# A change to a kernel

A Trainium2 kernel in Tile. Each change is traced through the code before it is run; then its result is given, and at the end why.

## The inputs

From the reference program:

~~~python
D_MODEL = 1024
BATCH = 1
SEQ = 512
DEPTH = 1
GRID_W = 64
HEAD_DIM = 64
A_HEADS = D_MODEL // (2 * HEAD_DIM)
A_KV_HEADS = A_HEADS // 4
A_WINDOW = 128
A_BLOCK = 128
B_HEADS = D_MODEL // (2 * HEAD_DIM)
B_KH_MAX = 8
B_KW = 16
D_FF = 4 * D_MODEL
EPS = 1e-6
A_WIDTH = A_HEADS * HEAD_DIM
A_KV_WIDTH = A_KV_HEADS * HEAD_DIM
B_WIDTH = B_HEADS * HEAD_DIM
IN_WIDTH = A_WIDTH + 2 * A_KV_WIDTH + 3 * B_WIDTH + 2 * D_MODEL
DEPTH_2 = 2
N_Q_HEADS = 8
N_KV_HEADS = 2
GQA_GROUP = N_Q_HEADS // N_KV_HEADS
ATTN_WIDTH = N_Q_HEADS * HEAD_DIM
KV_WIDTH = N_KV_HEADS * HEAD_DIM
N_CONV_GROUPS = 8
CONV_WIDTH = N_CONV_GROUPS * HEAD_DIM
MIX_WIDTH = ATTN_WIDTH + CONV_WIDTH
CONV_K = 3
WINDOW = 128
BLOCK = 128
D_FF_2 = 2816
NORM_EPS = 1e-6
Q_END = ATTN_WIDTH
K_END = Q_END + KV_WIDTH
V_END = K_END + KV_WIDTH
CB_END = V_END + CONV_WIDTH
CC_END = CB_END + CONV_WIDTH
CH_END = CC_END + CONV_WIDTH
IN_WIDTH_2 = CH_END
_drawn_inputs = setup_inputs
def setup_inputs(seed=0):
    out = dict(first_inputs(seed))
    for name, value in second_inputs(seed + 1).items():
        if name != "x":
            out[name + "_2"] = value
    return out
def setup_inputs(seed=0):
    import zlib
    import numpy as np
    out = dict(_drawn_inputs(seed))
    spreads = {}
    factors = {'norm_mix': 5.75,
     'b_gate': 21.407,
     'sink': 8.0,
     'rpb': 4.143,
     'attn_sink_2': 3.43,
     'norm_mlp': 6.297}
    for name, (base, spread) in spreads.items():
        noise = np.random.default_rng([zlib.crc32(name.encode()), seed]).standard_normal(out[name].shape)
        drawn = base * np.exp(spread * noise) if base else spread * noise
        out[name] = __import__('jax').numpy.asarray(drawn.astype(out[name].dtype))
    for name, factor in factors.items():
        out[name] = (out[name] * factor).astype(out[name].dtype)
    return out
~~~

## The kernel

This version passes the check below. Parts that the changes do not touch are left out, as marked.

~~~python
from contextlib import ExitStack
import numpy as np
import concourse.bass as bass
import concourse.tile as tile
from concourse import mybir
from concourse._compat import with_exitstack
F32 = mybir.dt.float32
F32R = mybir.dt.float32r
AF = mybir.ActivationFunctionType
ALU = mybir.AluOpType
PSUM = bass.MemoryType.PSUM
P = 128
S = 512
H = S // 2
D = 1024
KC = D // P
# ... lines 17 to 19 left out
QS = HD ** -0.5
UNIT = 1024
RAW_BUFS = 5
# ... lines 23 to 28 stand in the diff
VEC = {v: i for i, v in enumerate(VEC_NAMES)}
V_BG = 8 * len(VEC_NAMES)
V_CV = V_BG + 16
V_N = V_CV + 24
PRODUCTS = (1, 2, 6, 7, 5, 4, 3)
# ... lines 34 to 47 left out
    return [list(range(e - n, e)) for e, n in zip(ends, sizes)]
SLICES1 = cut([4, 4, 6, 6, 6, 6])
SLICES2 = cut([4, 6, 6, 6])
# ... lines 51 to 60 stand in the diff
        places, done = 3 * len(ps), 0
        for i, p in enumerate(ps):
            for j, group in enumerate(((1, 2), (6, 7), (5, 4))):
                steps += [("P", p, k) for k in group]
                upto = len(atoms) * (3 * i + j + 1) // places
                steps += atoms[done:upto]
                done = upto
            steps.append(("P", p, 3))
    s = len(slices) - 1
    steps += [("D", s, 0, 0), ("D", s, 1, 0)]
    for n in range(KC):
        steps += [("D", s, n, 1)] + ([("D", s, n + 2, 0)] if n + 2 < KC else [])
    return steps
def pairs1(ms):
    return [ms[i] for i in range(0, len(ms), 2)]
def pairs2(ms):
# ... lines 77 to 82 left out
def weight_plan():
    rows = np.arange(D)
# ... lines 85 to 87 left out
    def tile_(key, arr, layer, r, c, parts=(0, 1)):
        blocks[key] = (arr, layer, r, [c])
        items.extend((key, p) for p in parts)
    for key in MIX1_HEAD + FILL_AB + GB_ORDER:
# ... lines 92 to 94 left out
        elif kind == "qa":
# ... lines 96 to 102 left out
        for step in ffn_order(slices, pairs):
# ... lines 104 to 112 left out
    for l in range(2):
        for f in ("ffn1", "ffn2"):
# ... lines 115 to 122 left out
            for n in range(KC):
                tile_((l, "wo", n), "w_out_2", l, np.concatenate([attn_rows, 512 + half]), _block(0, n))
    units, where = [], {}
    for key, _ in items:
        if key in where:
            continue
        arr, layer, r, cols = blocks[key]
        if arr is None:
            where[key] = [(len(units), 0), (len(units) + 1, 0)]
            units += [[(name, layer, r, c)] for name, c in cols]
        else:
            w = len(r)
            last = units[-1] if units else None
            if last and not pair_unit(last, blocks) and sum(len(b[2]) for b in last) + w <= UNIT:
                where[key] = [(len(units) - 1, sum(len(b[2]) for b in last))]
                last.append((arr, layer, r, cols[0]))
            else:
                where[key] = [(len(units), 0)]
                units.append([(arr, layer, r, cols[0])])
# ... lines 142 to 150 left out
def mask_b():
    out = np.zeros((P, 2, 48), np.float32)
    for v, i in enumerate((0, 3)):
# ... lines 154 to 158 left out
    return out.reshape(P, 2 * 48)
@with_exitstack
def two_blocks(ctx, tc, plan, xT, wstream, vecs, sinks, rpb_g, dists, masks, outT):
# ... lines 162 to 167 stand in the diff
    at_p = ctx.enter_context(tc.tile_pool(name="at", bufs=3))
    sm_p = ctx.enter_context(tc.tile_pool(name="sm", bufs=3))
    acc_p = ctx.enter_context(tc.tile_pool(name="acc", bufs=3, space=PSUM))
    y_p = ctx.enter_context(tc.tile_pool(name="yp", bufs=1, space=PSUM))
    sp_p = ctx.enter_context(tc.tile_pool(name="sp", bufs=2, space=PSUM))
# ... lines 173 to 182 stand in the diff
    ident = cst.tile([P, P], F32, name="ident")
    ones = cst.tile([P, P], F32, name="ones")
    onec = cst.tile([P, 1], F32, name="onec")
    dummy = cst.tile([P, 1], F32, name="dummy")
    epst = cst.tile([P, 1], F32, name="epst")
    dst = cst.tile([P, 640], F32, name="dst")
    msk = cst.tile([P, 2, 48, 1], F32, name="msk")
    snk = cst.tile([P, 3, 8], F32, name="snk")
    nsnk = cst.tile([P, 3, 8], F32, name="nsnk")
    hbg = cst.tile([P, 16], F32, name="hbg")
# ... lines 193 to 198 stand in the diff
        assert len(got) == n, "no free slot"
        for i in got:
# ... lines 201 to 208 stand in the diff
    xl = [slot[2 * n + 1] for n in range(KC)]
    xop = list(zip(xh, xl))
    xs = []
    for i in range(4):
        s = slot[7 * i:7 * i + 7]
        lo, hi = slice(0, H), slice(H, S)
        xs.append({"b11": (s[0][:, lo], s[1][:, lo]), "t1": (s[0][:, hi], s[1][:, hi]),
# ... lines 216 to 218 left out
    st = {"unit": 0, "split": 0, "next": 0, "off": 0}
    raw, ready, live, sums_of, uses, combined = {}, {}, set(), {}, {}, set()
    for key, _ in items:
        for u, _ in where[key]:
            uses[u] = uses.get(u, 0) + 1
    def load_unit():
        u = st["unit"]
        if u >= len(units):
            return
        st["unit"] += 1
        w = sum(len(b[2]) for b in units[u])
        r = raw_p.tile([P, UNIT], F32, tag="raw", name=f"raw{u}")
        src = wstream[st["off"]: st["off"] + P * w].rearrange("(p f) -> p f", p=P)
        st["off"] += P * w
        nc.sync.dma_start(r[:, :w], src)
        raw[u] = r
    def parts_of(key, part):
        nk = len(blocks[key][2]) // P
        h = nk // 2
        return (0, h) if part == 0 else (h, nk)
    def combine(idx):
        if idx >= len(items) or idx in combined:
            return
        combined.add(idx)
        key, part = items[idx]
        if key[1:2] == ("P",) and part in (6, 7, 3):
            ra, rb = raw[where[key][0][0]], raw[where[key][1][0]]
            a11, a12, a21, a22 = ra[:, :S], ra[:, S:], rb[:, :S], rb[:, S:]
# ... lines 247 to 252 left out
    def split_item(idx):
        key, part = items[idx]
# ... lines 255 to 275 left out
        for u, _ in where[key]:
            uses[u] -= 1
            if uses[u] == 0:
                raw.pop(u)
                freed.append(u)
        while freed and min(freed) == st["oldest"]:
            freed.remove(st["oldest"])
            st["oldest"] += 1
            load_unit()
    freed = []
    st["oldest"] = 0
    def split_to(idx):
        oldest = min(live) if live else st["next"]
        idx = min(idx, oldest + RING - 1, len(items) - 1)
        while st["split"] <= idx:
            split_item(st["split"])
            st["split"] += 1
    def item(key, part, ahead=None):
        idx = st["next"]
        assert items[idx] == (key, part), (items[idx], (key, part))
        live.add(idx)
        split_to(idx + (AHEAD if ahead is None else ahead))
        st["next"] += 1
        return idx
    def done(idx):
        live.discard(idx)
        ready.pop(idx)
    class hid_of:
        def __init__(self, hid, ms):
            self.hid, self.ms = hid, ms
        def __len__(self):
            return len(self.ms)
        def __getitem__(self, k):
            return pair_of(self.hid[self.ms[k]])
    class Tile:
        def __init__(self, key, opnd, pool=None):
# ... lines 312 to 318 stand in the diff
            for kc in order:
                part = 0 if kc < parts_of(self.key, 0)[1] else 1
                for p in range(part + 1):
                    if p not in self.got:
                        self.fetch(p)
                h, lo = ready[self.got[part]]
                k0, k1 = parts_of(self.key, part)
                c = slice((kc - k0) * P, (kc - k0) * P + P)
                hx, lx = self.opnd[kc]
                self.n += 1
                end = self.n == len(self.opnd)
                nc.tensor.matmul(self.ps, h[:, c], hx, start=(self.n == 1), stop=False)
                nc.tensor.matmul(self.ps, h[:, c], lx, start=False, stop=False)
                nc.tensor.matmul(self.ps, lo[:, c], hx, start=False, stop=end)
                self.left[part] -= 1
                if self.left[part] == 0:
                    done(self.got[part])
        def mm_part(self, part):
            k0, k1 = parts_of(self.key, part)
            self.mm(range(k0, k1))
    deferred, evacs, spaced = [], [], []
    def flush():
        todo, deferred[:] = deferred[:], []
        for f in todo:
# ... lines 343 to 354 stand in the diff
        def one():
            held["t"] = Tile(key, opnd)
            held["t"].mm_part(0)
        def two():
# ... lines 359 to 365 stand in the diff
        t0 = Tile(keys[0], opnd)
        t0.mm(order[:n_e])
        t1 = Tile(keys[1], opnd)
        t1.mm(order[:n_e])
        if n_e:
            t0.mm(order[n_e:])
            t1.mm(order[n_e:])
        else:
            for t in (t0, t1):
                t.fetch(0)
                t.fetch(1)
            for kc in order:
                t0.mm([kc])
                t1.mm([kc])
        if after:
            second = after()
            t2 = Tile(keys[2], opnd)
            t2.mm(order[:3])
            second()
            evs[0](t0.ps)
            evs[1](t1.ps)
            t2.mm(order[3:])
            evs[2](t2.ps)
        else:
            evs[0](t0.ps)
            evs[1](t1.ps)
    def ft(name):
        return ft_p.tile([P, S], F32, tag="ft", name=name)
    def big(tag, name):
        return at_p.tile([P, 768], F32, tag=tag, name=name)
    def split_act(src, hi, lo):
        nc.scalar.copy(hi, src)
        nc.vector.tensor_tensor(lo, src, hi.bitcast(F32), ALU.subtract)
    def bank(name, wide=False):
        t = sp_p.tile([P, 1024], F32, tag="sp", name=name)
        return t if wide else t[:, :512]
# ... lines 402 to 420 stand in the diff
        add = squares(n, sqa, "a", adder=adder)
        nc.scalar.activation(xh[n], x[n], AF.Copy, scale=g)
# ... lines 423 to 429 stand in the diff
        g = gcols[:, n:n + 1]
        d = xs[n % 4]
# ... lines 432 to 438 stand in the diff
            u = ft(f"b11_{n}")
            nc.scalar.activation(u[:, lo], x[n][:, lo], AF.Copy, scale=g)
            nc.vector.scalar_tensor_tensor(t[:, lo], x[n][:, hi], g, u[:, lo], ALU.mult, ALU.subtract)
            nc.scalar.copy(s[0][:, lo], u[:, lo])
            nc.scalar.activation(t[:, hi], x[n][:, hi], AF.Copy, scale=g)
            nc.vector.tensor_tensor(s[1][:, lo], u[:, lo], s[0][:, lo].bitcast(F32), ALU.subtract)
            nc.scalar.copy(s[0][:, hi], t[:, lo])
            add = square()
            nc.vector.tensor_tensor(s[1][:, hi], t[:, lo], s[0][:, hi].bitcast(F32), ALU.subtract)
        else:
            t = ft(f"t23_{n}")
            u = ft(f"t4_{n}")
            nc.scalar.activation(s[2], x[n], AF.Copy, scale=g)
            nc.vector.scalar_tensor_tensor(t.rearrange("p (a q) -> p a q", a=2), x[n][:, None, hi].to_broadcast([P, 2, H]), g,
                                           xg.pop(n - 4).rearrange("p (a q) -> p a q", a=2), ALU.mult, ALU.subtract)
# ... lines 454 to 457 left out
            nc.vector.tensor_tensor(s[5], t, s[4].bitcast(F32), ALU.subtract)
            add = square()
            nc.vector.tensor_tensor(s[6][:, hi], u[:, lo], s[6][:, lo].bitcast(F32), ALU.subtract)
# ... lines 461 to 468 stand in the diff
            for i in range(4):
# ... lines 470 to 475 stand in the diff
        nc.vector.tensor_tensor(dg.rearrange("p (i t) -> p i t", i=4), ident[:, None, :].to_broadcast([P, 4, P]),
                                v4[:, :, None].to_broadcast([P, 4, P]), ALU.mult)
        return dg
    def spread(dg, sp):
        nc.tensor.matmul(sp, ones, dg, start=True, stop=True)
        return sp
    def make_inv(new_bank=bank, copy=True):
        vp = var_of(new_bank("varp"), "a")
        v4 = sm_p.tile([P, 4], F32, tag="v4", name="v4")
        nc.scalar.activation(v4, vp[:, 0:4], AF.Sqrt, bias=epst)
        nc.vector.reciprocal(v4, v4)
        dg = diagonal(v4)
        def second():
            sp = spread(dg, new_bank("spread"))
            if copy:
                nc.scalar.copy(inv, sp)
            return sp
        return second
    def preload(func):
        nc.scalar.activation(dummy, epst, func)
    def vcols(key):
        o = 8 * VEC[key]
        return vec[:, o:o + 8]
    def make_attention(kind, q, k, v, y, bias_of, sink_idx, band):
        def keys(i):
            return [i + b for b in band if 0 <= i + b < 4]
        state = {}
        def qk(s):
            c, i = divmod(s, 4)
            ks = keys(i)
            n = P * len(ks)
            sp = bank(f"s{kind}{s}", True).rearrange("p (g k) -> p g k", g=2)
# ... lines 508 to 510 left out
            for g in range(2):
                r = slice(HD * g, HD * g + HD)
                qs = slice(P * i, P * i + P)
                for j, (a, b) in enumerate(((qh, kh), (qh, kl), (ql, kh))):
                    nc.tensor.matmul(sp[:, g, :n], a[r, qs], b[r, sl], start=(j == 0), stop=(j == 2))
# ... lines 516 to 518 left out
            for g in range(2):
                nc.vector.tensor_tensor_reduce(
                    out=t[:, g, :n], in0=sp[:, g, :n], in1=bt[:, g, :n], scale=1.0, scalar=-3.0e38,
                    op0=ALU.add, op1=ALU.max, accum_out=mx[:, g:g + 1])
            nm = mx[:, 2:4]
            if sink_idx is None:
                nc.vector.tensor_scalar(nm, mx[:, 0:2], -1.0, None, ALU.mult)
            else:
# ... lines 527 to 529 left out
                nc.vector.tensor_tensor(mx[:, 4:6], nm, sv, ALU.add)
            state[s] = (t, mx, n, ks)
        def soft(s):
            t, mx, n, ks = state[s]
            if sink_idx is not None:
# ... lines 535 to 539 left out
            def rest():
                if sink_idx is not None:
                    nc.vector.tensor_tensor(den[:, 0:2], den[:, 0:2], mx[:, 6:8], ALU.add)
                nc.vector.reciprocal(den[:, 2:4], den[:, 0:2])
                for g in range(2):
                    nc.vector.tensor_scalar(t[:, g, :n], t[:, g, :n], den[:, 2 + g:3 + g], None, ALU.mult)
            return rest
        def tr(s):
            t, mx, n, ks = state[s]
            pp = bank(f"pt{kind}{s}", True)
            pv = pp.rearrange("p (j g q) -> p j g q", g=2, q=P)
            for j in range(len(ks)):
# ... lines 552 to 558 stand in the diff
            ks = state.pop(s)
            if i == 0:
                evacuate()
                flush()
            vh, vl = v(c)
            if i % 2 == 0:
                state["y"] = bank_y(f"y{kind}{s}").rearrange("p (a g q) -> p a g q", a=2, g=2)
            yp = state["y"]
            last = len(ks) - 1
            for jj, j in enumerate(ks):
# ... lines 569 to 577 stand in the diff
    def run_attention(steps, fillers, needs, head=1):
        n = len(steps)
        slots = n + TR_LAG + 1
        hold = [50, 51]
        assert all(i in free for i in hold)
        free[:] = [i for i in free if i not in hold]
        total = sum(f[1] for f in fillers)
        parts, have, cost = [], set(), [0.0]
        queue = list(fillers)
        def fill():
            if not parts:
                key, c, make = queue.pop(0)
                fs = make()
                parts.extend((key if i == len(fs) - 1 else None, c / len(fs), f) for i, f in enumerate(fs))
            key, c, f = parts.pop(0)
            cost[0] += c
            f()
            have.add(key)
        def fill_to(share, slack):
            while (queue or parts) and cost[0] < total * share - slack:
                fill()
        for _ in range(2 * head):
            fill()
        total -= cost[0]
        cost[0] = 0.0
        for s in range(slots):
# ... lines 604 to 610 stand in the diff
            if s > TR_LAG:
                k = s - TR_LAG - 1
                steps[k][3](steps[k][4])
            fill_to((s + 0.5) / slots, 0.45)
            if TR_LAG <= s < n + TR_LAG:
                steps[s - TR_LAG][2](steps[s - TR_LAG][4])
            if s < n:
                rest = steps[s][1](steps[s][4])
                split_to(st["next"] + 2)
                rest()
            fill_to((s + 1) / slots, 0.05)
        assert not queue and not parts
        evacuate()
        flush()
        give(hold)
    def scaled(ps, name, scale=1.0):
        t = ft(name)
        if scale == 1.0:
            nc.vector.tensor_tensor(t, ps, inv, ALU.mult)
        else:
            nc.vector.scalar_tensor_tensor(t, ps, scale, inv, ALU.mult, ALU.mult)
        return t
    def scaled_by_columns(ps, name, scale=1.0):
        t = ft(name)
        nc.vector.scalar_tensor_tensor(
            t.rearrange("p (c r) -> p r c", r=8), ps.rearrange("p (r c) -> p r c", r=8), scale,
            inv.rearrange("p (r c) -> p r c", r=8), ALU.mult, ALU.mult)
        return t
    def ev_split(ids, scale=1.0, turn=scaled):
        def f(ps):
            split_act(turn(ps, "evs", scale), slot[ids[0]], slot[ids[1]])
        return f
    def ev_v(ids, turn=scaled):
        def f(ps):
            t = turn(ps, "evv")
            def to_tokens():
                vp = bank("vtr")
                for j in range(4):
                    nc.tensor.transpose(vp[:, P * j:P * j + P], t[:, P * j:P * j + P], ident)
                split_act(vp, slot[ids[0]], slot[ids[1]])
            deferred.append(to_tokens)
        return f
    def y_plain(ids, frees, when_done=None):
        def f(c, ip, yp):
            if c not in ids:
                ids[c] = take(2, late=True)
            hi, lo = pair_of(ids[c])
            cs = slice(256 * ip, 256 * ip + 256)
            for g in range(2):
                r = slice(HD * g, HD * g + HD)
                src = yp[r, :, g, :]
                nc.scalar.copy(hi[r, cs].rearrange("p (a q) -> p a q", a=2), src)
                nc.vector.tensor_tensor(lo[r, cs].rearrange("p (a q) -> p a q", a=2), src,
                                        hi[r, cs].rearrange("p (a q) -> p a q", a=2).bitcast(F32), ALU.subtract)
            if ip == 1:
                give(frees(c))
                if c == 3 and when_done is not None:
                    when_done.append(True)
        return f
    def ev_res(n, scale, prepare):
        def f(ps):
            nc.vector.scalar_tensor_tensor(x[n], ps, scale, x[n], ALU.mult, ALU.add)
            if prepare:
                prepare(n)
        return f
# ... lines 676 to 683 left out
    for _ in range(RAW_BUFS - 2):
# ... lines 685 to 698 left out
    ar = list(range(KC))
# ... lines 700 to 710 left out
        def f(ps):
            nc.scalar.activation(mg[n], scaled(ps, "evg"), AF.Tanh, scale=0.5, bias=hbg[:, n:n + 1])
        return f
    def ev_pa(n):
        def f(ps):
            nc.vector.scalar_tensor_tensor(mg[n], mg[n], 1.0, ps, ALU.add, ALU.mult)
# ... lines 717 to 719 left out
        def f(ps):
            gbt[n] = t = scaled(ps, f"gb{n}")
            nc.scalar.activation(t, t, AF.Tanh, scale=0.5, bias=hbg[:, 8 + n:9 + n])
        return f
    def fill(key):
        def make():
# ... lines 726 to 732 left out
            ids = take(2)
# ... lines 734 to 740 left out
        def f(c, i):
            if (kind, c) not in bias_cache:
                bt = big("bias", f"al{kind}{c}").rearrange("p (g k) -> p g k", g=2)
                for g in range(2):
                    nc.vector.tensor_scalar(bt[:, g, :w], dst[:, d0:d0 + w], -(2.0 ** -(c + 4 * g + 1)), None, ALU.mult)
                bias_cache[(kind, c)] = bt
            bt = bias_cache[(kind, c)]
            return bt[:, :, P:] if i == 0 else bt
# ... lines 749 to 755 left out
    def rpb_bias(c, i):
# ... lines 757 to 761 left out
        if v != 1:
            for g in range(2):
                w = bt[:, g, lo:hi].rearrange("p (c r) -> p c r", r=8)
                nc.vector.tensor_tensor(w, w, msk[:, v // 2, lo // 8:hi // 8, :].to_broadcast([P, (hi - lo) // 8, 8]), ALU.add)
# ... lines 766 to 770 left out
    f_a = make_attention("a", ids_pair(qa), lambda c: pair_of(ka), lambda c: pair_of(va),
# ... lines 772 to 782 left out
    ybop = [pair_of(yb[k]) for k in range(4)]
    give([i for c in range(4) for i in ya[c]])
    mo = [take(2, late=True) for _ in range(KC)]
    def ev_pb(n):
        def f(ps):
            t = gbt.pop(n)
            nc.vector.scalar_tensor_tensor(
                t.rearrange("p (r c) -> p r c", r=8), t.rearrange("p (r c) -> p r c", r=8), 1.0,
                ps.rearrange("p (c r) -> p r c", r=8), ALU.add, ALU.mult)
            nc.vector.tensor_tensor(t, mg[n], t, ALU.add)
            nc.gpsimd.dma_start(x[n], xv[:, n, :])
            split_act(t, slot[mo[n][0]], slot[mo[n][1]])
        return f
    for key in GB_ORDER:
        if key[0] == "gb":
            linear(key, xop, ev_gb(key[1]))
# ... lines 799 to 816 stand in the diff
            key = (name, "P", m)
            if p == 1:
                held[m] = {"X": acc_p.tile([P, S], F32, tag="acc", name=f"X{m}"), "g": ft(f"g{m}"), "u": ft(f"u{m}")}
            d = held[m]
            if p in (2, 7):
                d["YZ"] = bank(f"YZ{m}")[:, :H]
# ... lines 823 to 825 left out
            for k in range(4):
                hx, lx = xs[k][A_OF[p]]
                c = slice(P * k, P * k + P)
                first = k == 0 and p in (1, 2, 7)
                skip = p not in (1, 2, 7)
                nc.tensor.matmul(out, h[:, c], hx, start=first, stop=False, skip_group_check=skip)
# ... lines 832 to 837 left out
            elif p == 2:
                nc.vector.tensor_tensor(g[:, lo], out, g[:, lo], ALU.add)
            elif p == 6:
                nc.scalar.copy(u[:, lo], out)
            elif p == 7:
                nc.scalar.copy(u[:, hi], out)
            elif p == 5:
                nc.scalar.copy(g[:, hi], out)
                nc.vector.tensor_tensor(u[:, hi], u[:, hi], g[:, hi], ALU.add)
            elif p == 4:
                nc.vector.tensor_tensor(u[:, lo], out, u[:, lo], ALU.add)
            else:
                later.extend(finish(m, g, u, out, hid))
                held.pop(m)
# ... lines 852 to 859 stand in the diff
                s = xs[k]["slots"][2 * (j // 2):]
                c = slice(P * k, P * k + P)
                first, skip = j < 2 and k == 0, j >= 2
                nc.tensor.matmul(ps, h[:, c], s[0], start=first, stop=False, skip_group_check=skip)
                nc.tensor.matmul(ps, h[:, c], s[1], start=False, stop=False, skip_group_check=skip)
                nc.tensor.matmul(ps, l[:, c], s[0], start=False, stop=(k == 3), skip_group_check=skip)
            done(idx)
# ... lines 867 to 915 stand in the diff
        nc.vector.scalar_tensor_tensor(g[:, lo], g[:, lo], 0.0, inv[:, lo], ALU.max, ALU.mult)
        nc.vector.scalar_tensor_tensor(u, u, 0.0, inv, ALU.max, ALU.mult)
        nc.scalar.activation(g, g, AF.Square)
        nc.scalar.activation(u, u, AF.Square)
        def split(k, t):
            hid[k] = take(2, late=True)
            split_act(t, *pair_of(hid[k]))
        return [lambda: split(m, g), lambda: split(m + 1, u)]
    def finish_silu(m, g, u, c12, hid):
        lo, hi = slice(0, H), slice(H, S)
        nc.vector.tensor_tensor(g[:, hi], c12, inv[:, hi], ALU.mult)
        nc.vector.tensor_tensor(g[:, lo], g[:, lo], inv[:, lo], ALU.mult)
        nc.vector.tensor_tensor(u, u, inv, ALU.mult)
        def split():
            hid[m] = take(2, late=True)
# ... lines 931 to 938 stand in the diff
        f4 = sm_p.tile([P, 4], F32, tag="f4", name="f4")
        nc.vector.tensor_scalar(v4, vp[:, 4:8], EPS, EPS, ALU.add, ALU.mult)
        nc.vector.tensor_tensor(v4, v4, vp[:, 0:4], ALU.add)
# ... lines 942 to 945 left out
        def second():
            nc.scalar.copy(inv, spread(dg, bank_y("spread")))
            nc.vector.reciprocal(f4, f4)
            dg2 = diagonal(f4)
            def residual():
                invf = big("bias", "invf")[:, :S]
                nc.scalar.copy(invf, spread(dg2, bank_y("invf")))
                def times(n):
                    return lambda: nc.vector.scalar_tensor_tensor(x[n], x[n], gf[:, n:n + 1], invf, ALU.mult, ALU.mult)
# ... lines 955 to 961 stand in the diff
        cs = [take(2, late=True) for _ in range(4)]
        nc.vector.tensor_tensor(inv2, inv, inv, ALU.mult)
        def tap(j, c):
            o = V_CV + 12 * l + 4 * j + c
            return vec[:, o:o + 1]
        def ev_conv(kind, c):
            def f(ps):
                if kind == "cc":
                    tmp["cc"] = u = ft("cc")
                    nc.vector.tensor_tensor(u, ps, inv2, ALU.mult)
                elif kind == "ch":
                    u = tmp["cc"]
                    nc.vector.tensor_tensor(u, u, ps, ALU.mult)
                    tmp["y"] = yv = ft("cy")
                    nc.scalar.activation(yv, u, AF.Copy, scale=tap(2, c))
                    nc.vector.scalar_tensor_tensor(yv[:, 1:], u[:, :S - 1], tap(1, c), yv[:, 1:], ALU.mult, ALU.add)
                    nc.vector.scalar_tensor_tensor(yv[:, 2:], u[:, :S - 2], tap(0, c), yv[:, 2:], ALU.mult, ALU.add)
                else:
                    b = scaled(ps, "cb")
                    nc.vector.tensor_tensor(b, b, tmp["y"], ALU.mult)
                    split_act(b, *pair_of(cs[c]))
            return f
        def fl(key):
            def make():
                if key[0] == "q":
                    qs[key[1]] = take(2)
                    return halves((l,) + key, xop, ev_split(qs[key[1]], QS))
                return halves((l,) + key, xop, ev_conv(*key))
            return (key, 1.0, make)
        f_c = make_attention(f"c{l}", ids_pair(qs), lambda c: pair_of(ks), lambda c: pair_of(vs),
                             y_plain(ys, lambda c: qs[c] + (ks + vs if c == 3 else [])),
                             alibi(f"c{l}", 384, 256), 1 + l, (-1, 0))
        run_attention([(*f_c, s) for s in range(16)], [fl(k) for k in FILL_C],
# ... lines 995 to 1010 stand in the diff
        (nc.sync if n % 2 else nc.scalar).dma_start(outT[P * n:P * n + P, :], x[n])
    assert st["next"] == len(items)
def kernel(**inputs):
# ... lines 1014 to 1031 left out
    for (name, layer), i in VEC.items():
        v = inp[name] if layer is None else inp[name][layer]
# ... lines 1034 to 1059 left out
~~~

## The check

Each version is built for the chip and then run in the instruction-level simulator with its race detector on. The run must end, and the outputs must be finite and agree with the reference within bounds. A version can fail by a data race, a semaphore race, a deadlock, NaN or inf, wrong values, a read of memory that it has not written, or a refusal by the build. The simulator fills memory that was never written with NaN and refuses most reads of bytes that still belong to an earlier tile. Tile gives a tile its slot at its first write; tiles of one tag take their slots in the order in which the code first writes them, while other ready work may be reordered; a deadlock over slots is found when the kernel is built.

## Change 1, to the kernel above

~~~diff
--- before.py
+++ after.py
@@ -23,6 +23,8 @@
 RING = 7
 AHEAD = 5
 TR_LAG = 2
+NORM = (8, 10)
+PLAIN = 1
 VEC_NAMES = [("norm_mix", 0), ("norm_mlp", 0), ("norm_final", None),
              ("ffn1_norm_2", 0), ("ffn1_norm_2", 1), ("mix_norm_2", 0), ("mix_norm_2", 1),
              ("ffn2_norm_2", 0), ("ffn2_norm_2", 1), ("final_norm_2", None)]
@@ -51,10 +53,11 @@
 def ffn_order(slices, pairs):
     steps = []
     first = pairs(slices[0])
-    a, b = first[0], first[1]
-    steps += [("R", a, 0), ("R", a, 1), ("R", a, 2), ("norm", 0), ("R", a, 3), ("P", b, 1), ("norm", 1)]
-    steps += [("P", b, k) for k in PRODUCTS[1:]]
-    steps += [("P", p, k) for p in first[2:] for k in PRODUCTS]
+    plain = min(PLAIN, len(first) - 1)
+    todo = [("R", p, j) for p in first[:plain] for j in range(4)]
+    todo += [("P", p, k) for p in first[plain:] for k in PRODUCTS]
+    for i, step in enumerate(todo):
+        steps += [("norm", h) for h in range(2) if NORM[h] == i] + [step]
     for s in range(1, len(slices)):
         ps = pairs(slices[s])
         atoms = [("D", s - 1, n, part) for n in range(KC) for part in range(2)]
@@ -162,6 +165,7 @@
     nc = tc.nc
     items, blocks, units, where = plan
     cst = ctx.enter_context(tc.tile_pool(name="cst", bufs=1))
+    slot_p = ctx.enter_context(tc.tile_pool(name="slot", bufs=1))
     raw_p = ctx.enter_context(tc.tile_pool(name="raw", bufs=RAW_BUFS))
     wt_p = ctx.enter_context(tc.tile_pool(name="wt", bufs=RING))
     ft_p = ctx.enter_context(tc.tile_pool(name="ft", bufs=5))
@@ -173,10 +177,13 @@
     ctx.enter_context(tc.manual_schedule())
     xt = cst.tile([P, KC, S], F32, name="xt")
     x = [xt[:, n, :] for n in range(KC)]
-    slot = [cst.tile([P, S], F32R, name=f"r{n}") for n in range(50)]
-    pth = cst.tile([P, 768], F32R, name="pth")
-    ptl = cst.tile([P, 768], F32R, name="ptl")
-    slot += [pth[:, :S], ptl[:, :S]]
+    whole, slot = [None] * 52, [None] * 52
+    def use_slot(i, dtype):
+        whole[i] = slot_p.tile([P, S if i < 50 else 768], dtype, tag=f"r{i}", name=f"r{i}")
+        slot[i] = whole[i][:, :S]
+        return slot[i]
+    for i in range(52):
+        use_slot(i, F32R)
     inv = cst.tile([P, S], F32, name="inv")
     inv2 = cst.tile([P, S], F32, name="inv2")
     vec = cst.tile([P, V_N], F32, name="vec")
@@ -193,6 +200,7 @@
     gfg = cst.tile([P, KC], F32, name="gfg")
     sqa = inv
     free = list(range(16, 52))
+    plain = set()
     def take(n, late=False):
         ids = [i for i in free if i >= 28] if late else list(free)
         got = ids[:n]
@@ -201,8 +209,15 @@
             free.remove(i)
         return got
     def give(ids):
+        for i in ids:
+            if i in plain:
+                plain.remove(i)
+                use_slot(i, F32R)
         free.extend(ids)
         free.sort()
+    def as_f32(i):
+        plain.add(i)
+        return use_slot(i, F32)
     def pair_of(ids):
         return slot[ids[0]], slot[ids[1]]
     xh = [slot[2 * n] for n in range(KC)]
@@ -312,7 +327,8 @@
             self.key, self.opnd, self.n, self.got = key, opnd, 0, {}
             self.left = [b - a for a, b in (parts_of(key, 0), parts_of(key, 1))]
             pool, tag = pool or (acc_p, "acc")
-            self.ps = pool.tile([P, S], F32, tag=tag, name="_".join(str(k) for k in key).replace("(", "").replace(")", ""))
+            name = "_".join(str(k) for k in key).replace("(", "").replace(")", "")
+            self.ps = bank(name) if tag == "sp" else pool.tile([P, S], F32, tag=tag, name=name)
         def fetch(self, part):
             self.got[part] = item(self.key, part)
         def mm(self, order):
@@ -343,12 +359,14 @@
             f()
     def evacuate():
         todo, evacs[:] = evacs[:], []
-        for f in todo:
+        for _, f in todo:
             f()
-    def linear(key, opnd, evac):
-        t = Tile(key, opnd)
+    def linear(key, opnd, evac, pool=None, before=None):
+        t = Tile(key, opnd, pool)
         t.mm(range(len(opnd)))
         flush()
+        if before:
+            before()
         evac(t.ps)
     def halves(key, opnd, evac):
         held = {}
@@ -359,7 +377,7 @@
             held["t"].mm_part(1)
             flush()
             evacuate()
-            evacs.append(lambda: evac(held["t"].ps))
+            evacs.append((key, lambda: evac(held["t"].ps)))
         return [one, two]
     def linear2(keys, opnd, evs, order, late, after=None):
         n_e = len(order) - late
@@ -402,19 +420,28 @@
     def bank_y(name):
         return y_p.tile([P, 512], F32, tag="y", name=name)
     sums, xg = {}, {}
-    def squares(n, acc, key, scale=None, adder=None, apart=False, out=None):
-        sq = acc if n == 0 else ft(f"sq{key}{n}")
+    sq_slots, late_sums = [], []
+    def square_slot():
+        sq_slots.extend(take(1, late=True))
+        return as_f32(sq_slots[-1])
+    def squares(n, acc, key, scale=None, adder=None, apart=KC, alone=False):
+        own = n >= apart
+        sq = square_slot() if own else acc if n == 0 else ft(f"sq{key}{n}")
         if scale is None:
             nc.scalar.activation(sq, x[n], AF.Square)
         else:
             nc.scalar.activation(sq, x[n], AF.Square, scale=scale)
+        def total():
+            sums[key] = [acc]
+            if n:
+                (adder or nc.vector).tensor_tensor(acc, acc, sq, ALU.add)
         def add():
-            if n == KC - 1 and apart:
-                sums[key] = (acc, sq)
-                return
-            sums[key] = (acc if out is None else out,)
-            if n:
-                (adder or nc.vector).tensor_tensor(sums[key][0], acc, sq, ALU.add)
+            if own and alone:
+                sums[key].append(sq)
+            elif own:
+                late_sums.append(total)
+            else:
+                total()
         return add
     def prep(n, gcols, adder=None):
         g = gcols[:, n:n + 1]
@@ -423,7 +450,7 @@
         nc.vector.scalar_tensor_tensor(xl[n], x[n], g, xh[n].bitcast(F32), ALU.mult, ALU.subtract)
         add()
     def prep_last(n, gcols):
-        add = squares(n, sqa, "a", apart=True)
+        add = squares(n, sqa, "a", apart=7, alone=True)
         nc.scalar.activation(x[n], x[n], AF.Copy, scale=gcols[:, n:n + 1])
         add()
     def prep_pairs(n, gcols, second=None):
@@ -432,7 +459,7 @@
         s = d["slots"]
         lo, hi = slice(0, H), slice(H, S)
         def square():
-            return squares(n, sqa, "a", None if second is None else second[:, n:n + 1])
+            return squares(n, sqa, "a", None if second is None else second[:, n:n + 1], apart=4)
         if n < 4:
             t = big("bias", f"xg{n}")[:, :S] if n < 3 else inv2
             xg[n] = t
@@ -461,8 +488,8 @@
         add()
         if second is not None:
             if n == 0:
-                sums["fp"] = bank_y("sqf")
-            squares(n, sums["fp"], "f", out=ft("sqf") if n == KC - 1 else None)()
+                xg["f"] = square_slot()
+            squares(n, xg["f"], "f", apart=4)()
     def var_of(vp, *keys):
         for m, key in enumerate(keys):
             two = sums.pop(key)
@@ -470,6 +497,9 @@
                 for j, acc in enumerate(two):
                     nc.tensor.matmul(vp[:, 4 * m + i:4 * m + i + 1], acc[:, P * i:P * i + P], onec,
                                      start=(j == 0), stop=(j == len(two) - 1))
+        assert not late_sums
+        give(sq_slots)
+        sq_slots.clear()
         return vp
     def diagonal(v4):
         dg = ft("dg")
@@ -552,7 +582,7 @@
                 for g in range(2):
                     nc.tensor.transpose(pv[:, j, g, :], t[:, g, P * j:P * j + P], ident)
             w = 256 * len(ks)
-            split_act(pp[:, :w], pth[:, :w], ptl[:, :w])
+            split_act(pp[:, :w], whole[50][:, :w], whole[51][:, :w])
             state[s] = ks
         def pv_(s):
             c, i = divmod(s, 4)
@@ -569,9 +599,9 @@
                 blk = slice(P * j, P * j + P)
                 pc = slice(256 * jj, 256 * jj + 256)
                 out = yp[:, i % 2, :, :].rearrange("p g q -> p (g q)")
-                nc.tensor.matmul(out, vh[:, blk], pth[:, pc], start=(jj == 0), stop=False)
-                nc.tensor.matmul(out, vh[:, blk], ptl[:, pc], start=False, stop=False)
-                nc.tensor.matmul(out, vl[:, blk], pth[:, pc], start=False, stop=(jj == last))
+                nc.tensor.matmul(out, vh[:, blk], whole[50][:, pc], start=(jj == 0), stop=False)
+                nc.tensor.matmul(out, vh[:, blk], whole[51][:, pc], start=False, stop=False)
+                nc.tensor.matmul(out, vl[:, blk], whole[50][:, pc], start=False, stop=(jj == last))
             if i % 2 == 1:
                 y(c, i // 2, yp)
         return qk, soft, tr, pv_
@@ -604,7 +634,7 @@
             if s < n:
                 while not set(needs(s)) <= have:
                     fill()
-                if needs(s):
+                if any(key[-len(k):] == k for k in needs(s) for key, _ in evacs):
                     evacuate()
                 steps[s][0](steps[s][4])
             evacuate()
@@ -799,18 +829,16 @@
         else:
             linear(key, ybop, ev_pb(key[1]))
     give([i for c in range(4) for i in yb[c]])
-    def out_linear(prefix, op, order, scale, prepare):
+    LAST_POOL = {KC - 2: (y_p, "y"), KC - 1: (sp_p, "sp")}
+    def out_linear(prefix, op, order, scale, prepare, before):
         keys = [prefix + ("wo", n) for n in range(KC)]
         linear2(keys[:2], op, [ev_res(0, scale, prepare), ev_res(1, scale, prepare)], order, 1)
         for n in range(2, KC):
-            linear(keys[n], op, ev_res(n, scale, prepare))
+            linear(keys[n], op, ev_res(n, scale, prepare), LAST_POOL.get(n), before if n == KC - 1 else None)
         preload(AF.Sqrt)
-    out_linear((), [pair_of(i) for i in mo], ar, 0.5, lambda n: prep_pairs(n, vcols(("norm_mlp", 0))))
-    for i in mo:
-        give(i)
     A_OF = {1: "b11", 2: "b21", 6: "t2", 7: "t3", 5: "t1", 4: "t4", 3: "b22"}
     def feed_forward(name, slices, pairs, start, finish, scale, prepare):
-        held, tiles, hid = {}, {}, {}
+        held, tiles, hid = {"plain": []}, {}, {}
         norm, later = {}, []
         lo, hi = slice(0, H), slice(H, S)
         def product(m, p):
@@ -852,8 +880,13 @@
         def plain(m, j):
             key = (name, "R", m)
             if j == 0:
-                held[m] = [(acc_p.tile([P, S], F32, tag="acc", name=f"R{m}_{i}"), ft(f"r{m}_{i}")) for i in range(2)]
-            ps, t = held[m][j % 2]
+                held[m] = []
+                for i in range(2):
+                    ids = take(1, late=True)
+                    ps = bank(f"R{m}_{i}") if held["plain"] else acc_p.tile([P, S], F32, tag="acc", name=f"R{m}_{i}")
+                    held[m].append((ps, as_f32(ids[0]), ids))
+                held["plain"].append(m)
+            ps, t, _ = held[m][j % 2]
             idx = item(key, j, 0)
             h, l = ready[idx]
             for k in range(4):
@@ -867,49 +900,60 @@
             if j < 2:
                 nc.scalar.copy(t[:, hi], ps[:, lo])
         def plain_end(m):
-            (p0, t0), (p1, t1) = held.pop(m)
+            (p0, t0, i0), (p1, t1, i1) = held.pop(m)
             for ps, t in ((p0, t0), (p1, t1)):
                 nc.vector.tensor_tensor(t[:, hi], ps[:, hi], t[:, hi], ALU.add)
                 nc.scalar.copy(t[:, lo], ps[:, lo])
             later.extend(finish(m, t0, t1, t0[:, hi], hid))
-        def down(s, n, part):
+            later.append(lambda: give(i0 + i1))
+        def down(s, n, part, before):
             assert not spaced
             last = s == len(slices) - 1
-            while part == 1 and not set(slices[s]) <= set(hid):
+            while not set(slices[s] if part else slices[s][:len(slices[s]) // 2]) <= set(hid):
                 later.pop(0)()
             if part == 0:
-                tiles[n] = Tile((name, "D", s, n), hid_of(hid, slices[s]), None if last or n % 2 else (y_p, "y"))
+                pool = (LAST_POOL.get(n) if before else None) if last else None if n % 2 else (y_p, "y")
+                tiles[n] = Tile((name, "D", s, n), hid_of(hid, slices[s]), pool)
             tiles[n].mm_part(part)
             if part == 1:
                 if last and n == 0:
                     preload(AF.Sqrt)
+                if last and n == KC - 1 and before:
+                    before()
                 ev_res(n, scale, prepare if last else None)(tiles.pop(n).ps)
                 if n == KC - 1:
                     for m in slices[s]:
                         give(hid.pop(m))
-        for step in ffn_order(slices, pairs):
-            if step[0] == "P":
-                todo = later[:1]
-                del later[:1]
-                product(*step[1:])
-                for f in todo:
-                    f()
-                split_to(st["next"] - 1 + AHEAD)
-                flush()
-                if spaced:
-                    spaced.pop(0)()
-            elif step[0] == "R":
-                plain(*step[1:])
-                split_to(st["next"] - 1 + AHEAD)
-            elif step[0] == "D":
-                down(*step[1:])
-                if later:
-                    later.pop(0)()
-            elif step[1] == 0:
-                norm["second"] = start()
-            else:
-                norm["second"]()
-                plain_end(pairs(slices[0])[0])
+        def first():
+            plain(pairs(slices[0])[0], 0)
+        def rest(before=None):
+            for step in ffn_order(slices, pairs)[1:]:
+                if step[0] == "P":
+                    todo = later[:1]
+                    del later[:1]
+                    product(*step[1:])
+                    for f in todo:
+                        f()
+                    split_to(st["next"] - 1 + AHEAD)
+                    flush()
+                    if spaced:
+                        spaced.pop(0)()
+                elif step[0] == "R":
+                    plain(*step[1:])
+                    for _ in range(-(-len(late_sums) // (4 - step[2]))) if len(late_sums) else ():
+                        late_sums.pop(0)()
+                    split_to(st["next"] - 1 + AHEAD)
+                elif step[0] == "D":
+                    down(*step[1:], before)
+                    if later:
+                        later.pop(0)()
+                elif step[1] == 0:
+                    norm["second"] = start()
+                else:
+                    norm["second"]()
+                    for m in held["plain"]:
+                        plain_end(m)
+        return first, rest
     def finish_relu(m, g, u, c12, hid):
         lo, hi = slice(0, H), slice(H, S)
         nc.vector.scalar_tensor_tensor(g[:, hi], c12, 0.0, inv[:, hi], ALU.max, ALU.mult)
@@ -931,8 +975,6 @@
             split_act(u, *pair_of(hid[m]))
         return [lambda: nc.scalar.activation(g, g, AF.Silu), lambda: nc.vector.tensor_tensor(u, u, g, ALU.mult), split]
     gf = vcols(("norm_final", None))
-    feed_forward("mlp", SLICES1, pairs1, lambda: make_inv(bank_y), finish_relu, 1.0,
-                 lambda n: prep_pairs(n, gfg, gf))
     def boundary_inv():
         vp = var_of(bank_y("varp"), "a", "f")
         v4 = sm_p.tile([P, 4], F32, tag="v4", name="v4")
@@ -955,7 +997,7 @@
                 spaced.extend(times(n) for n in range(KC))
             deferred.append(residual)
         return second
-    def mix2(l):
+    def mix2(l, before):
         qs, ys, tmp = {0: take(2)}, {}, {}
         ks, vs = take(2), take(2)
         linear2([(l,) + k for k in MIX2_HEAD], xop, [ev_split(qs[0], QS), ev_split(ks), ev_v(vs)], ar, 1, make_inv)
@@ -995,16 +1037,26 @@
                       lambda s: [("q", s // 4)] if s >= 4 else [])
         both = [ys[c] for c in range(4)] + cs
         out_linear((l,), [pair_of(i) for i in both], [4, 5, 6, 7, 0, 1, 2, 3], 1.0,
-                   lambda n: prep_pairs(n, vcols(("ffn2_norm_2", l))))
+                   lambda n: prep_pairs(n, vcols(("ffn2_norm_2", l))), before)
         for i in both:
             give(i)
+    mlp = feed_forward("mlp", SLICES1, pairs1, lambda: make_inv(bank_y), finish_relu, 1.0,
+                       lambda n: prep_pairs(n, gfg, gf))
+    out_linear((), [pair_of(i) for i in mo], ar, 0.5, lambda n: prep_pairs(n, vcols(("norm_mlp", 0))), mlp[0])
+    for i in mo:
+        give(i)
+    rest = mlp[1]
     for l in range(2):
-        feed_forward((l, "ffn1"), SLICES2, pairs2, (lambda: make_inv(bank_y)) if l else boundary_inv, finish_silu, 0.5,
-                     lambda n: prep(n, vcols(("mix_norm_2", l))))
-        mix2(l)
-        feed_forward((l, "ffn2"), SLICES2, pairs2, lambda: make_inv(bank_y), finish_silu, 0.5,
-                     (lambda n: prep_last(n, vcols(("final_norm_2", None)))) if l else
-                     (lambda n: prep_pairs(n, vcols(("ffn1_norm_2", 1)))))
+        ffn1 = feed_forward((l, "ffn1"), SLICES2, pairs2, (lambda: make_inv(bank_y)) if l else boundary_inv, finish_silu,
+                            0.5, lambda n: prep(n, vcols(("mix_norm_2", l))))
+        ffn2 = feed_forward((l, "ffn2"), SLICES2, pairs2, lambda: make_inv(bank_y), finish_silu, 0.5,
+                            (lambda n: prep_last(n, vcols(("final_norm_2", None)))) if l else
+                            (lambda n: prep_pairs(n, vcols(("ffn1_norm_2", 1)))))
+        rest(ffn1[0])
+        ffn1[1]()
+        mix2(l, ffn2[0])
+        rest = ffn2[1]
+    rest()
     last = make_inv(copy=False)()
     for n in range(KC):
         nc.vector.tensor_tensor(x[n], x[n], last, ALU.mult)
~~~

### Trace

1. Hunks in order.
- Constants `NORM = (8, 10)`, `PLAIN = 1`.
- `ffn_order`: positions of the two norm steps.
- Pool `slot_p`, bufs=1, tags `r0`..`r51`; `whole[50]`, `whole[51]` replace `pth`, `ptl`.
- `plain` set, `give`, `as_f32`: a slot is remade as an F32 or F32R tile.
- `Tile`: tag "sp" goes through `bank`.
- `evacs` carry keys; `linear` gains `pool`, `before`.
- `squares`: late squares go to slots, adds to `late_sums`; the "f" sum leaves the `y` bank.
- `var_of` asserts and returns `sq_slots`.
- `tr`, `pv_` use `whole`.
- `run_attention`: conditional `evacuate`.
- `LAST_POOL`: n=6 on `y`, n=7 on `sp`.
- `plain`, `plain_end`, `down`; `first`/`rest` split.
- Call order at the end.

2. Step order. `todo` indices 0–3 are R, 4–10 are products 1,2,6,7,5,4,3 of the second pair. Norm 0 precedes index 8 and norm 1 precedes index 10. The MLP has `pairs1` = [0, 2], so 11 steps, and index 10 exists. Does `finish` read `inv` too early? It runs in product 3 and in `plain_end`, both after `norm["second"]()`. Item order: `before()` follows the last matmuls of tile 7, and `[1:]` drops exactly ("R", a, 0), so the `items[idx]` assert sees the old sequence. `pairs2` is left out.

3. `first()` moved ahead of `prep_pairs(7)`. With j=0, `s = xs[k]["slots"][0:]` reads `s[0]`, `s[1]` for k=0..3. The `n < 4` branch writes both halves of both, and n=0..6 are already evacuated in `out_linear` and in the last `down`. j=2 reads `s[2]`, `s[3]` and runs in `rest`, after n=7. On the accumulation: R0 starts at j=0 and continues at j=2 without start. The Trainium skill, "PSUM — Partial Sum Buffer", states that a starting matmul clears the written-bits of its own bank only. R0 holds its bank throughout, and tile 7 sits in `sp`, so no other start touches it.

4. Late slots, ids 28–51, 24 in all.
- First `out_linear`: `mo` 16, squares n=4..7 take 4, `plain` 2: 22.
- MLP end: `hid` 6×2 = 12, "a" 4, `xg["f"]` 1, "f" 4, `plain` 2: 23, reached at n=7 before `give(hid.pop(m))`.
- `mix2` end: 16+4+2 = 22. ffn2 layer 0: 12+4+2 = 18. Last ffn2: 12+1 = 13.
- Middle slices need 12+12 = 24; `sq_slots` return at index 8 and `i0 + i1` within a few steps of index 10.
"no free slot" does not fire on these counts.

5. Stale handles. `xh`, `xl`, `xs` hold slots 0–27, and `as_f32` only receives ids from `take(1, late=True)`, so those tiles are never remade. `ev_split` and `whole[50]` are looked up when the instruction is written, and operand lists that `pair_of` builds earlier hold ids that stay taken until their `give`. At the 23 peak slot 50 can become F32. It is given back in `var_of` or through `later`, well before `assert all(i in free for i in hold)`. `tr` then writes `whole[50][:, :w]` before `pv_` reads `pc` within `w`. The set `plain` and the function `plain` live in different scopes; `give` sees the set.

6. One buffer per tag: can a new tile's first write wait on a reader written later? `give(sq_slots)` follows the `var_of` matmuls. `give(i0 + i1)` is appended after the `finish` lambdas, so it runs after both splits. Every reader precedes the remake. Tile `t` has `t[:, hi]` written by the j<2 copy and `t[:, lo]` in `plain_end`, before `finish` reads them. Some remade tiles are never written (the final `give`, or `give` followed by `as_f32`). A tile gets its slot at first write, so these take none; beyond that the Trainium skill does not say.

7. Sums. n=0..3 add at once; n=4..7 queue `total`. With 8 queued: j=1 pops ceil(8/3)=3, j=2 ceil(5/2)=3, j=3 2. With 4 queued: 2, 1, 1. `assert not late_sums` holds at index 8. `xg["f"]` is written by the n=0 Square, since `sq = acc`. `prep` keeps `apart=KC` and queues nothing. In `prep_last`, n=6 leaves `[acc]` and n=7 appends `sq`, so `var_of` accumulates two matmuls per column. The operands are SBUF F32 against the F32 `onec`, and all eight chunks are counted.

8. PSUM. `acc` (3): R0 and R1 live until index 10, and X is written at index 4, which makes 3. The next X follows product 3. Before R0, tiles 4 and 5 are evacuated in code order. `y` (1): tile 6, then `varp` at index 8, `spread` at 10, `invf` at the flush after product 3, each read before the next is written. `sp` (2): tile 7 is evacuated straight after `first()`, and YZ takes one at p=2 and one at p=7. `bank` returns 512 fp32 columns, one bank per matmul. The pool sizes are unchanged at 3+1+4 = 8 banks.

9. `ft` (5). The plain tiles have left this tag. At the ffn1 boundary `g`, `u`, `dg`, `dg2` make 4. After index 10 `later` holds six entries; the next pair's `g`, `u` join the previous two for 4, and six product steps drain the list before that pair finishes. Any use inside `split_item` is left out.

10. `down`. MLP: after index 10 `later` = [split1, give, split2, split3]. Products 1 and 2 of pair 4 pop two. `upto` = 16·1//6 = 2. D(0,0,0) needs {0,1}, which are present, and reads k=0,1; the step pops split2, and part 1 pops split3. `assert not spaced`: the 8 entries arrive at index 10 of ffn1. If `pairs2` gives one pair per index, as `hid[m]` in `finish_silu` indicates, 14 more products precede the first D.

11. Conditional `evacuate`. For attention C, `k` = ("q", c) matches the tail of (l, "q", c), so a pending write of `qs[c]` is emitted before `qk`. Other pending evacuations run in the unconditional `evacuate()` one line later. The `needs` functions of A and B are left out.

12. Closures. The layer-0 ffn2 `rest` runs when l=1, but its `prepare` was chosen at l=0 and names ("ffn1_norm_2", 1) as a constant. The ffn1 lambda that reads `l` runs in its own trip. `gf` is defined before `mlp`. SBUF use is the same 50×2048 + 2×3072 bytes per partition, and no manual semaphore is added or removed.

13. No printed line yields a fault. The riskiest new access is the first write to a remade slot tile under bufs=1, closed by `later.append(lambda: give(i0 + i1))` and by `give(sq_slots)` standing after the matmuls. The remaining exposure is the builder's treatment of unwritten tiles and the unprinted `needs`. The version is expected to pass.

Verdict before the run: it passes the check (chance of passing: 73 in 100).

### Result

The version passed the check.

## Why change 1 passed

A near version deadlocked:

~~~text
DeadlockException: Deadlock detected!
Tile YZ2_7531 (needed by I-7532, InstMatmult from kernel.py::847) is waiting for a slot of tag 'sp' of pool 'sp' (bufs=2); all of that tag's slots are held by R1_0_7417, R1_1_7418.
Tile raw137_7726 (needed by I-7727, InstDMACopy from kernel.py::236) is waiting for a slot of tag 'raw' of pool 'raw' (bufs=5); all of that tag's slots are held by raw132_7287, raw133_7395, raw134_7397, raw135_7549, raw136_7551.
If the tiles on a line above must be live at the same time, raise bufs= for their tag or give some of them another tag.
  line 1096, in kernel: with tile.TileContext(nc) as tc:
~~~

From that version to this one (the hunks that bear on the fault; 11 others are left out):

~~~diff
--- before.py
+++ after.py
@@ -25,5 +25,5 @@
 TR_LAG = 2
 NORM = (8, 10)
-PLAIN = 2
+PLAIN = 1
 VEC_NAMES = [("norm_mix", 0), ("norm_mlp", 0), ("norm_final", None),
              ("ffn1_norm_2", 0), ("ffn1_norm_2", 1), ("mix_norm_2", 0), ("mix_norm_2", 1),
~~~

The tight place in that version is the `sp` tag (`bufs=2`) at the head of a feed-forward with three or more pairs in the first slice. In `plain`, the line `ps = bank(f"R{m}_{i}") if held["plain"] else acc_p.tile(...)` puts the first plain pair on `acc` and any later one on `sp`. Plain tiles are released only by `plain_end`, in the norm 1 step, which `NORM = (8, 10)` places before index 10.

With `PLAIN = 2` and three or more pairs in the first slice, indices 0–7 are R steps, so `R1_0` and `R1_1` take both `sp` slots. Index 8 is product 1 of pair 2; index 9 is product 2, whose matmul first writes `bank(f"YZ{m}")`. That write needs a slot freed only by code written after it. The message names exactly this: `YZ2_7531` waits for `sp`, held by `R1_0_7417` and `R1_1_7418`. The `raw` line is likely a consequence of the stalled products.

The MLP escaped in that version because `min(PLAIN, len(first) - 1)` is 1 for its two pairs.

With `PLAIN = 1`, `held["plain"]` is empty at the only j=0 call, so no R tile takes `sp`. The wo or D tile 7 placed there is evacuated right after `before()`, and the YZ tiles at indices 5 and 7 find slots. The rule comes from the code and the message: with each engine's order fixed by `manual_schedule`, a tag's first write cannot wait on a reader written later that is queued behind work needing that write.

On a chip. No chip run of this version is shown, and a pass in the simulator leaves that open.

The trace in hindsight. Step 8 decided it: R0 and R1 on `acc` with X making 3, and `sp` left to tile 7 and YZ. It did not name `PLAIN = 1` as the guard, and step 13 ranked the remade slots as riskiest instead.

Two counts are off, both on the safe side. Step 4 says middle slices need 12+12 = 24 late slots, but `ffn_order` emits all 16 atoms of the previous slice before the last pair's product 3, so `give(hid.pop(m))` comes before that pair's `take`: the peak is 12+8 = 20 in the MLP and, with one pair per index, at most 12+10 = 22 in the others. Step 10's 14 products are those of the first slice only; with six pairs in the next slice `upto` is 16·1//18 = 0 at the first place, so four more products come before the first D, 18 in all.

Steps 2 and 10 rested on the left-out `pairs2`; the names `R1_0` and `YZ2` agree with one pair per index. Step 3 rested on the left-out `"slots"` entry, step 9 on `split_item`, step 11 on the `needs` of A and B. The pass settles these for this build and run, along with the doubt over tiles that are never written.

To carry over. When a change moves accumulators onto a PSUM tag with few slots, list in code order which tiles of that tag are still unread at each new first write, for every value the step-order constants produce in each caller.
